# A change to a kernel

A Trainium2 kernel in raw Bass. Each change is traced through the code before it is run; then its result is given, and at the end why.

## The inputs

From the reference program:

~~~python
D_MODEL = 1024
BATCH = 1
SEQ = 1024
DEPTH = 2
GRID_W = 64
RET_HEADS = 4
RET_DK = 128
RET_DV = 128
RET_CHUNK = 128
NA_HEADS = 8
NA_DH = 64
NA_KH = 8
NA_KW = 16
GQA_HEADS = 8
GQA_KV_HEADS = 2
GQA_DH = 64
Q_BLOCK = 128
ROPE_THETA = 10000.0
RMS_EPS = 1e-6
LN_EPS = 1e-5
RET_W = RET_HEADS * RET_DV
NA_W = NA_HEADS * NA_DH
GQA_W = GQA_HEADS * GQA_DH
GQA_KV_W = GQA_KV_HEADS * GQA_DH
IN_SEGMENTS = (
    ("ret_q", RET_HEADS * RET_DK, False),
    ("ret_k", RET_HEADS * RET_DK, False),
    ("ret_v", RET_W, True),
    ("ret_z", RET_W, False),
    ("na_q", NA_W, False),
    ("na_k", NA_W, False),
    ("na_v", NA_W, True),
    ("na_z", NA_W, False),
    ("gqa_q", GQA_W, False),
    ("gqa_k", GQA_KV_W, False),
    ("gqa_v", GQA_KV_W, True),
    ("gqa_z", GQA_W, False),
    ("gate_a", D_MODEL, False),
    ("gate_b", D_MODEL, False),
    ("gate_c", D_MODEL, False),
)
D_IN = sum(s for _, s, _ in IN_SEGMENTS)
def setup_inputs(seed: int = 0) -> dict:
    key = jax.random.key(seed)
    ks = jax.random.split(key, 16)
    beta = (8.0 * DEPTH) ** -0.25
    x = jax.random.normal(ks[0], (BATCH, SEQ, D_MODEL), jnp.float32)
    seg_keys = jax.random.split(ks[1], len(IN_SEGMENTS))
    parts = [_dense(sk, (DEPTH, D_MODEL, size), D_MODEL, beta if is_v else 1.0)
             for sk, (_, size, is_v) in zip(seg_keys, IN_SEGMENTS)]
    w_in = jnp.concatenate(parts, axis=-1)
    eps = 2.0 ** (-5.0 - jnp.arange(RET_HEADS, dtype=jnp.float32))
    theta0 = jnp.log((1.0 - eps) / eps)
    ret_theta_fwd = theta0[None] + 0.1 * jax.random.normal(ks[2], (DEPTH, RET_HEADS), jnp.float32)
    ret_theta_bwd = theta0[None] + 0.1 * jax.random.normal(ks[3], (DEPTH, RET_HEADS), jnp.float32)
    ret_gn_gain = 1.0 + 0.02 * jax.random.normal(ks[4], (DEPTH, RET_W), jnp.float32)
    na_rpb = 0.02 * jax.random.normal(ks[5], (DEPTH, NA_HEADS, 2 * NA_KH - 1, 2 * NA_KW - 1), jnp.float32)
    gqa_q_norm = 1.0 + 0.02 * jax.random.normal(ks[6], (DEPTH, GQA_DH), jnp.float32)
    gqa_k_norm = 1.0 + 0.02 * jax.random.normal(ks[7], (DEPTH, GQA_DH), jnp.float32)
    w_branch_a = _dense(ks[8], (DEPTH, RET_W, D_MODEL), RET_W, beta)
    w_branch_b = _dense(ks[9], (DEPTH, NA_W, D_MODEL), NA_W, beta)
    w_branch_c = _dense(ks[10], (DEPTH, GQA_W, D_MODEL), GQA_W, beta)
    w_out = _dense(ks[11], (DEPTH, D_MODEL, D_MODEL), D_MODEL, beta)
    ln_gain = 1.0 + 0.02 * jax.random.normal(ks[12], (DEPTH, D_MODEL), jnp.float32)
    ln_bias = 0.02 * jax.random.normal(ks[13], (DEPTH, D_MODEL), jnp.float32)
    return {"x": x, "w_in": w_in, "ret_theta_fwd": ret_theta_fwd, "ret_theta_bwd": ret_theta_bwd,
            "ret_gn_gain": ret_gn_gain, "na_rpb": na_rpb, "gqa_q_norm": gqa_q_norm,
            "gqa_k_norm": gqa_k_norm, "w_branch_a": w_branch_a, "w_branch_b": w_branch_b,
            "w_branch_c": w_branch_c, "w_out": w_out, "ln_gain": ln_gain, "ln_bias": ln_bias}
def setup_inputs(seed=0):
    import zlib
    import numpy as np
    out = dict(_drawn_inputs(seed))
    spreads = {}
    factors = {'ret_theta_fwd': 22.408,
     'ret_gn_gain': 21.75,
     'na_rpb': 36.422,
     'gqa_q_norm': 8.0,
     'gqa_k_norm': 8.0,
     'w_branch_b': 8.0,
     'w_branch_c': 8.0}
    for name, (base, spread) in spreads.items():
        noise = np.random.default_rng([zlib.crc32(name.encode()), seed]).standard_normal(out[name].shape)
        drawn = base * np.exp(spread * noise) if base else spread * noise
        out[name] = __import__('jax').numpy.asarray(drawn.astype(out[name].dtype))
    for name, factor in factors.items():
        out[name] = (out[name] * factor).astype(out[name].dtype)
    return out
~~~

## The kernel

This version passes the check below. Parts that the changes do not touch are left out, as marked.

~~~python
import math
from contextlib import ExitStack
import concourse.bass as bass
from concourse import mybir
F32 = mybir.dt.float32
F32R = mybir.dt.float32r
BF16 = mybir.dt.bfloat16
ALU = mybir.AluOpType
ACT = mybir.ActivationFunctionType
AX = mybir.AxisListType
P = 128
BANK = 512
D_MODEL, SEQ, DEPTH = 1024, 1024, 2
NT = SEQ // P
NF = D_MODEL // P
GRID_W, NA_KH, NA_KW, NA_HEADS, DH = 64, 8, 16, 8, 64
RET_HEADS, DK, CHUNK = 4, 128, 128
KV_HEADS = 2
BR = 512
NB = BR // P
RPB_H, RPB_W = 2 * NA_KH - 1, 2 * NA_KW - 1
PAD_W = 2 * GRID_W - 1
REL_ROWS = 14
NEG = -1.0e30
ALPHA = (2.0 * DEPTH) ** 0.25
LN_EPS, RMS_EPS = 1e-5, 1e-6
RING = 4
RAW = 3
# ... lines 29 to 33 left out
BLOCKS = []
def _block(name, weight, col, ncol, kt, reader):
    BLOCKS.append((name, weight, col, ncol, kt, reader))
def _project(*names):
    for n in names:
        _block(n, "w_in", COL[n], 256 if n == "ckv" else 512, NF, "act")
def _merge(gate, wb):
    for f in range(2):
        _block(f"{gate}{f}", "w_in", COL[gate] + f * BANK, BANK, NF, "act")
        _block(f"{wb}{f}", wb, f * BANK, BANK, NB, "dve")
# ... lines 44 to 51 left out
INDEX = {b[0]: i for i, b in enumerate(BLOCKS)}
CHUNKS = [(i, k) for i, b in enumerate(BLOCKS) for k in range(b[4])]
FIRST_CHUNK = [sum(b[4] for b in BLOCKS[:i]) for i in range(len(BLOCKS) + 1)]
def reads_before(block, reader):
    return 8 * sum(b[5] == reader for b in BLOCKS[:block])
BRANCH = (("nz", "gb", "w_b"), ("rz", "ga", "w_a"), ("cz", "gc", "w_c"))
TURN_O, TURN_Y, TURN_X = (0, 8, 16), 24, 32
TURNS = 40
AFTER_TURN = {"gb0": TURN_O[0], "ga0": TURN_O[1], "gc0": TURN_O[2], "out0": TURN_Y}
SPILLED = 16 * NT
X_PIECES = 6
TURN_LAG = 2
def na_keys(qt):
    i = qt
    first = min(max(2 * i - NA_KH // 2, 0), SEQ // GRID_W - NA_KH)
    rows = NA_KH + (1 if 2 <= i <= NT - 3 else 0)
    return first * GRID_W, rows * GRID_W, first - 2 * i + NA_KH - 1 - 1
class Steps:
    def __init__(self, eng, sem):
        self.eng, self.sem, self.n = eng, sem, 0
    def done(self, ins):
        self.n += 1
        ins.then_inc(self.sem, 1)
    def wait(self):
        self.eng.wait_ge(self.sem, self.n)
def hybrid_encoder(nc, x, w_in, theta_f, theta_b, gn_gain, rpb, q_norm, k_norm, w_a, w_b, w_c, w_out,
                   ln_g, ln_b, c_ident, c_rope, c_axial, c_pos, c_edge, c_band, out):
    ysum = nc.dram_tensor("ysum", (SEQ, D_MODEL), F32, kind="Internal").ap()
    skew = nc.dram_tensor("skew", (NA_HEADS * RPB_H, GRID_W * PAD_W), F32, kind="Internal").ap()
# ... lines 81 to 85 left out
    with ExitStack() as ctx:
        def sb(name, shape, dt=F32):
            return ctx.enter_context(nc.sbuf_tensor(name, shape, dt))
        def sem(name):
            return ctx.enter_context(nc.semaphore(name))
        xT_hi = sb("xT_hi", [P, NF, SEQ], F32R)
        xT_lo = sb("xT_lo", [P, NF, SEQ], F32R)
        oT = sb("oT", [P, 2, NB, SEQ], F32R)
        w_hi = sb("w_hi", [P, RING, BANK], F32R)
        w_lo = sb("w_lo", [P, RING, BANK], F32R)
# ... lines 96 to 101 left out
        ps = ctx.enter_context(nc.psum_tensor("ps", [P, 8 * BANK], F32))
        def bank(u, n=1):
            return ps[:, u * BANK:(u + n) * BANK]
        LEN = NB * SEQ
        buf_a = work[:, 0:LEN].rearrange("p (c s) -> p c s", c=NB)
        buf_b = work[:, LEN:2 * LEN].rearrange("p (c s) -> p c s", c=NB)
        buf_c = work[:, 2 * LEN:3 * LEN].rearrange("p (c s) -> p c s", c=NB)
        REST = 3 * LEN
        def rest(a, n):
            return work[:, REST + a:REST + a + n]
        def rowtile(buf, t):
            return buf[:, :, t * P:(t + 1) * P]
        def heads64(buf, t):
            return rowtile(buf, t).rearrange("p c (g d) -> p c g d", d=DH)
        used = [0]
        def take(n):
            used[0] += n
            return small[:, used[0] - n:used[0]]
# ... lines 120 to 139 left out
        def outer_bank(c):
            return bank(4 + 2 * (c % 2), 2).rearrange("p (h w e) -> p h w e", h=RET_HEADS, w=2)
# ... lines 142 to 151 left out
        w_ready = sem("w_ready")
        w_used = sem("w_used")
        bank_full = sem("bank_full")
        read_act = sem("read_act")
        read_dve = sem("read_dve")
        turned = [sem(f"turn_{k}") for k in ("full", "hi", "lo")]
        turn_full, turn_hi, turn_lo = turned
        gated = sem("gated")
        y_part = sem("y_part")
        y_spilled = sem("y_spilled")
        yprev_landed = sem("yprev_landed")
        bias_landed = sem("bias_landed")
        bias_made = sem("bias_made")
        attn = []
        for a in ("na", "gqa"):
            attn.append({k: sem(f"{a}_{k}") for k in (
                "s_full", "neg_max", "p_ready", "pt_full", "pt_act", "pt_dve", "pv_done", "o_norm", "q_staged")})
        ret_consts = sem("ret_consts")
        dec_dve = sem("dec_dve")
        dec_act = sem("dec_act")
        qk_roped = sem("qk_roped")
        v_weighted = sem("v_weighted")
        kv_full = sem("kv_full")
        kvf_read = sem("kvf_read")
        kvb_read = sem("kvb_read")
# ... lines 177 to 195 left out
        ln_var = sem("ln_var")
        ln_rstd = sem("ln_rstd")
        ln_shift = sem("ln_shift")
        ln_unit = sem("ln_unit")
        ln_scaled = sem("ln_scaled")
        ln_done = sem("ln_done")
        x_stored = sem("x_stored")
        act_step = sem("act_step")
        dve_step = sem("dve_step")
        pool_step = sem("pool_step")
        layer_end = sem("layer_end")
        per_layer = (w_landed + [pad_made, rpb_landed, skew_stored, w_ready, w_used, bank_full, read_act, read_dve, turn_full, turn_hi,
                     turn_lo, gated, y_part, y_spilled, yprev_landed, bias_landed, bias_made]
                     + [s for d in attn for s in d.values()]
                     + [ret_consts, dec_dve, dec_act, qk_roped, v_weighted, kv_full, kvf_read, kvb_read, states_made,
                        rt_full, rt_read, rs_full, rs_ready, ro_full, ro_copied, rx_read, gn_var, gn_rstd,
                        gain_landed, gqa_consts, ss_made, rms_made, kst_made, kt_full, kt_read, xres_landed,
                        lnp_landed, ln_var, ln_rstd, ln_shift, ln_unit, ln_scaled, ln_done, x_stored, act_step, dve_step, pool_step, layer_end])
        bias_tab = rest(0, NA_HEADS * REL_ROWS * GRID_W).rearrange("p (h j c) -> p h j c", h=NA_HEADS, j=REL_ROWS)
        na_p = [rest(7168, 576), rest(7744, 576)]
        na_pt = [rest(8320, BANK), rest(8832, BANK)]
        na_pt_tail = [rest(9344, P), rest(9472, P)]
        band = na_pt[0][:, 0:GRID_W]
        st_all = rest(0, 14 * BANK).rearrange("p (c h e) -> p c h e", c=14, h=RET_HEADS)
        rope_tmp = [rest(0, BANK), rest(BANK, BANK)]
        rope = rest(7168, 1024).rearrange("p (t w d) -> p t w d", t=NT, w=2)
        v_w = [rest(7168 + 1024 * s, 1024).rearrange("p (w h e) -> p w h e", w=2, h=RET_HEADS) for s in range(2)]
        kT = [rest(7168 + 1024 * s, BANK).rearrange("p (h i) -> p h i", h=RET_HEADS) for s in range(2)]
        qT = [rest(7680 + 1024 * s, BANK).rearrange("p (h i) -> p h i", h=RET_HEADS) for s in range(2)]
        pos = rest(9216, 256)
        decay_mat = rest(9472, BANK)
        gain_row = rest(7168, BANK)
        group_stats = rest(0, NT * RET_HEADS * 6).rearrange("p (c h k) -> p c h k", c=NT, h=RET_HEADS)
        g_p = [rest(0, 1024), rest(1024, 1024)]
        g_pt = [rest(2048, 1024), rest(3072, 1024)]
        q_stage = [rest(4096 + 1024 * s, 1024).rearrange("p (h w d) -> p h w d", h=8, w=2) for s in range(2)]
# ... lines 232 to 242 left out
        def _(pe):
            def product(b, after_tile=None):
                name, _, _, ncol, kt, _ = BLOCKS[b]
                by_channel = name in ("nq", "nk")
                for k in range(kt):
                    n = FIRST_CHUNK[b] + k
                    pe.wait_ge(w_ready, n + 1)
                    s = n % RING
                    for u in range(8):
# ... lines 252 to 271 left out
                        if k == kt - 1:
                            mm.then_inc(bank_full, 1)
                            if after_tile:
                                after_tile(u)
                    if k < kt - 1:
                        mm.then_inc(w_used, 1)
            def banks_read(b):
                if reads_before(b, "act"):
                    pe.wait_ge(read_act, reads_before(b, "act"))
                if reads_before(b, "dve"):
                    pe.wait_ge(read_dve, reads_before(b, "dve"))
            def bank_free(b, u):
                name = BLOCKS[b][0]
                if name in ("nq", "nz", "rz"):
                    return
                if name in AFTER_TURN:
                    pe.wait_ge(turn_lo, AFTER_TURN[name] + 5 + u // 2)
                    return
                prev = BLOCKS[b - 1]
                which = read_act if prev[5] == "act" else read_dve
                pe.wait_ge(which, reads_before(b - 1, prev[5]) + u + 1)
            def turn_tile(t, first, width, dst, source, signals=turned):
                for f in range(width):
                    mm = pe.transpose(dst[:, f * P:(f + 1) * P], source(t, f), ident[:])
                mm.then_inc(signals[0], 1)
            def turn(first, width, source_ready, source, bank_read=None, signals=turned):
                for t in range(NT):
                    source_ready(t)
                    if t >= 4:
                        pe.wait_ge(signals[2], first + t - 3)
                    elif bank_read:
                        pe.wait_ge(bank_read[0], bank_read[1] + 2 * t + 2)
                    turn_tile(t, first, width, bank(2 * (t % 4), 2), source, signals)
            def branch_end(m):
                z, gate, wb = BRANCH[m]
                if m < 2:
                    product(INDEX[z])
                turn(TURN_O[m], NB, lambda t: pe.wait_ge(gated, 8 * m + t + 1), lambda t, f: buf_a[:, f, t * P:(t + 1) * P],
                     (read_act, reads_before(INDEX[z], "act")) if m < 2 else None)
                for f in range(2):
                    product(INDEX[f"{gate}{f}"])
                    product(INDEX[f"{wb}{f}"])
            def last_product():
                b = INDEX["out1"]
                base = reads_before(b, "dve")
                for t in range(NT):
                    pe.wait_ge(read_dve, base - 8 + t + 1 if t < 4 else base + t - 3)
                    for k in range(NF):
                        if t == 0:
                            pe.wait_ge(w_ready, FIRST_CHUNK[b] + k + 1)
                        hi, lo = xT_hi[:, k, t * P:(t + 1) * P], xT_lo[:, k, t * P:(t + 1) * P]
                        pe.matmul(bank(t % 4), hi, out_w[:, 0, k], start=k == 0, stop=False)
                        pe.matmul(bank(t % 4), hi, out_w[:, 1, k], start=False, stop=False)
                        mm = pe.matmul(bank(t % 4), lo, out_w[:, 0, k], start=False, stop=k == NF - 1)
                    mm.then_inc(bank_full, 1)
                    if t >= TURN_LAG:
                        turn_next_x(t - TURN_LAG)
                for t in range(NT - TURN_LAG, NT):
                    turn_next_x(t)
            def turn_next_x(t):
                if t == 0:
                    pe.wait_ge(read_dve, reads_before(INDEX["out1"], "dve"))
                pe.wait_ge(ln_done, t + 1)
                if t >= 2:
                    pe.wait_ge(turn_lo, TURN_X + t - 1)
                turn_tile(t, TURN_X, NF, bank(4 + 2 * (t % 2), 2), lambda t, f: x_res[:, t, f * P:(f + 1) * P])
            def attention(a, scores, n_keys, v_tile, before_pv):
                sig = attn[a]
                events = [0]
                turned_at = {}
                def s_step(i):
                    scores(i)
                def t_step(i):
                    pe.wait_ge(sig["p_ready"], i + 1)
                    if events[0]:
                        pe.wait_ge(sig["pt_act"], events[0])
                        pe.wait_ge(sig["pt_dve"], events[0])
                    probs = (na_p, g_p)[a][i % 2]
                    n = n_keys(i)
                    for j in range((n + P - 1) // P):
                        w = min(P, n - j * P)
                        mm = pe.transpose(bank(4, 2)[0:w, j * P:(j + 1) * P], probs[:, j * P:j * P + w], ident[:])
                    mm.then_inc(sig["pt_full"], 1)
                    events[0] += 1
                    turned_at[i] = events[0]
                def q_step(qt):
                    pe.wait_ge(sig["q_staged"], qt + 1)
                    if events[0]:
                        pe.wait_ge(sig["pt_act"], events[0])
                        pe.wait_ge(sig["pt_dve"], events[0])
                    for h in range(8):
                        mm = pe.transpose(bank(4, 2)[:, h * P:(h + 1) * P],
                                          q_stage[qt % 2][:, h].rearrange("p w d -> p (w d)"), ident[:])
                    mm.then_inc(sig["pt_full"], 1)
                    events[0] += 1
                    q_turned[qt] = events[0]
                def v_step(i):
                    qt, h = i // 8, i % 8
                    pe.wait_ge(sig["pt_act"], turned_at[i])
                    pe.wait_ge(sig["pt_dve"], turned_at[i])
                    if h == 0 and qt >= 2:
                        pe.wait_ge(sig["o_norm"], qt - 1)
                    turned = (na_pt, g_pt)[a][i % 2]
                    n = n_keys(i)
                    steps = (n + P - 1) // P
                    for j in range(steps):
                        w = min(P, n - j * P)
                        probs = na_pt_tail[i % 2][0:w] if w < P else turned[:, j * P:(j + 1) * P]
                        mm = pe.matmul(bank(6 + qt % 2)[:, h * DH:(h + 1) * DH], probs, v_tile(i, j)[0:w],
                                       start=j == 0, stop=j == steps - 1)
                    mm.then_inc(sig["pv_done"], 1)
                if a == 1:
                    q_step(0)
                    s_step(0)
                s_step(1)
                for i in range(64):
                    t_step(i)
                    if a == 1 and i % 8 == 4 and i // 8 + 1 < NT:
                        q_step(i // 8 + 1)
                    if i + 2 < 64:
                        s_step(i + 2)
                    if i >= 1:
                        v_step(i - 1)
                v_step(63)
            q_turned = {}
            def start_na(u):
                if u == 4:
                    pe.wait_ge(read_act, reads_before(INDEX["nv"], "act") + 2)
                    na_scores(0)
            def na_scores(i):
                sig, (qt, h) = attn[0], (i // 8, i % 8)
                if i >= 2:
                    pe.wait_ge(sig["neg_max"], i - 1)
                key, n, _ = na_keys(qt)
                dst = bank(2 * (i % 2), 2)
                part = slice(64 * (h % 2), 64 * (h % 2) + 64)
                q = buf_a[part, h // 2, qt * P:(qt + 1) * P]
                k = buf_b[part, h // 2]
                inner = n > BANK
                mm = pe.matmul(dst[:, 0:BANK], q, k[:, key:key + BANK], start=True, stop=not inner)
                if inner:
                    pe.matmul(dst[:, 0:GRID_W], row_pick[:, 1], row_neg[:], start=False, stop=True)
                    pe.matmul(dst[:, BANK:n], q, k[:, key + BANK:key + n], start=True, stop=False)
                    mm = pe.matmul(dst[:, BANK:n], row_pick[:, 0], row_neg[:], start=False, stop=True)
                mm.then_inc(sig["s_full"], 1)
            def gqa_scores(i):
                sig, (qt, h) = attn[1], (i // 8, i % 8)
                if i >= 2:
                    pe.wait_ge(sig["p_ready"], i - 1)
                if h == 0:
                    pe.wait_ge(sig["pt_act"], q_turned[qt])
                    pe.wait_ge(sig["pt_dve"], q_turned[qt])
                q = q_stack[qt % 2][:, h]
                for half in range(2):
                    for w in range(2):
                        mm = pe.matmul(bank(2 * (i % 2) + half), q,
                                       k_stack[:, 2 * (h // 4) + w, half * BANK:(half + 1) * BANK],
                                       start=w == 0, stop=w == 1)
                mm.then_inc(sig["s_full"], 1)
            def retention():
                for c in range(NT):
# ... lines 433 to 439 left out
                    for h in range(RET_HEADS):
                        mm = pe.matmul(dst[:, h], buf_b[:, h, c * P:(c + 1) * P], v_w[c % 2][:, :, h], start=True, stop=True)
                    mm.then_inc(kv_full, 1)
                pe.wait_ge(kvf_read, NT)
                pe.wait_ge(kvb_read, NT)
                turn_chunk(0)
                for c in range(NT):
# ... lines 447 to 452 left out
                    for h in range(RET_HEADS):
                        mm = pe.matmul(bank(2)[:, h * P:(h + 1) * P], k_c[:, h], q_c[:, h], start=True, stop=True)
                    mm.then_inc(rs_full, 1)
                    if c == 0:
                        pe.wait_ge(states_made, 1)
# ... lines 458 to 474 left out
            def turn_chunk(c):
                if c >= 1:
                    pe.wait_ge(rt_read, 2 * c)
                for u, buf in enumerate((buf_b, buf_a)):
                    for h in range(RET_HEADS):
                        mm = pe.transpose(bank(u)[:, h * P:(h + 1) * P], buf[:, h, c * P:(c + 1) * P], ident[:])
                mm.then_inc(rt_full, 1)
# ... lines 482 to 519 left out
        def _(act):
            step = Steps(act, act_step)
            def read_block(name, dst, func=ACT.Copy, scale=1.0):
                b = INDEX[name]
                ncol = BLOCKS[b][3]
                for u in range(8):
                    act.wait_ge(bank_full, 8 * b + u + 1)
                    act.activation(dst(u), bank(u)[:, 0:ncol], func, scale=scale).then_inc(read_act, 1)
            def rows(buf):
                return lambda u: rowtile(buf, u)
            def turn_read(t, first, width, dst, src, signals=turned):
                act.wait_ge(signals[0], first + t + 1)
                for half in range(width // 4):
                    ins = act.activation(dst[:, 4 * half:4 * half + 4, t * P:(t + 1) * P],
                                         src[:, half * BANK:(half + 1) * BANK].rearrange("p (f s) -> p f s", f=4), ACT.Copy)
                ins.then_inc(signals[1], 1)
            def turn_reads(first, width, dst, signals=turned):
                for t in range(NT):
                    turn_read(t, first, width, dst, bank(2 * (t % 4), 2), signals)
            def last_product():
                for t in range(NT + TURN_LAG):
                    if t >= TURN_LAG:
                        turn_read(t - TURN_LAG, TURN_X, NF, xT_hi, bank(4 + 2 * (t % 2), 2))
                    if t < NT:
                        act.wait_ge(ln_shift, t + 1)
                        act.activation(x_res[:, t], x_res[:, t], ACT.Identity, scale=rstd[:, t:t + 1],
                                       bias=sumsq[:, t:t + 1]).then_inc(ln_unit, 1)
            def branch_end(m):
                z, gate, wb = BRANCH[m]
                if m < 2:
                    read_block(z, rows(buf_b), ACT.Silu)
                turn_reads(TURN_O[m], NB, oT[:, 0])
                for f in range(2):
                    b = INDEX[f"{gate}{f}"]
                    for u in range(8):
                        act.wait_ge(bank_full, 8 * b + u + 1)
                        if f == 1:
                            act.wait_ge(y_part, 16 * m + u + 1)
                        act.activation(rowtile(buf_c, u), bank(u), ACT.Sigmoid).then_inc(read_act, 1)
            def attention(a, n_keys):
                sig = attn[a]
                events = [0]
                def exps(i):
                    act.wait_ge(sig["neg_max"], i + 1)
                    if a == 0:
                        src = na_p[i % 2][:, 0:n_keys(i)]
                    else:
                        src = bank(2 * (i % 2), 2)
                        if i >= 2:
                            act.wait_ge(sig["pt_full"], turned_at[i - 2])
                    act.activation((na_p, g_p)[a][i % 2][:, 0:n_keys(i)], src, ACT.Exp, bias=neg_max[:, i % 2:i % 2 + 1],
                                   accum_out=row_sum[:, i:i + 1]).then_inc(sig["p_ready"], 1)
                def q_read(qt):
                    events[0] += 1
                    act.wait_ge(sig["pt_full"], events[0])
                    act.activation(q_stack[qt % 2][:, 0:4], bank(4).rearrange("p (h q) -> p h q", h=4),
                                   ACT.Copy).then_inc(sig["pt_act"], 1)
                turned_at = {}
                if a == 1:
                    q_read(0)
                exps(0)
                exps(1)
                for i in range(64):
                    events[0] += 1
                    turned_at[i] = events[0]
                    act.wait_ge(sig["pt_full"], events[0])
                    if i >= 2:
                        act.wait_ge(sig["pv_done"], i - 1)
                    act.activation((na_pt, g_pt)[a][i % 2][:, 0:BANK], bank(4), ACT.Copy).then_inc(sig["pt_act"], 1)
                    if a == 1 and i % 8 == 4 and i // 8 + 1 < NT:
                        q_read(i // 8 + 1)
                    if i + 2 < 64:
                        exps(i + 2)
            def decays():
                act.wait_ge(dec_dve, 1)
                step.done(act.activation(scratch8[:, 8:16], scratch8[:, 0:8], ACT.Exp, scale=-1.0))
                step.wait()
                act.activation(scratch8[:, 0:8], scratch8[:, 8:16], ACT.Ln, bias=1.0).then_inc(dec_act, 1)
                act.wait_ge(dec_dve, 2)
                act.activation(decay_w, decay_arg, ACT.Exp)
                act.activation(decay_chunk, decay, ACT.Exp, scale=float(CHUNK)).then_inc(dec_act, 1)
            turn_reads(0, NF, xT_hi, first_turn)
            act.dma_start(out[0], x[0]).then_inc(x_copied, 16)
            with act.Fori(0, DEPTH) as layer:
                step.n = 0
                read_block("nq", lambda u: buf_a[:, u // 2, (u % 2) * BANK:(u % 2 + 1) * BANK], scale=DH ** -0.5)
                read_block("nk", lambda u: buf_b[:, u // 2, (u % 2) * BANK:(u % 2 + 1) * BANK])
                act.wait_ge(skew_stored, 64)
                read_block("nv", rows(buf_c))
                attention(0, lambda i: na_keys(i // 8)[1])
                branch_end(0)
                act.wait_ge(y_part, 16)
                read_block("rq", rows(buf_a))
                read_block("rk", rows(buf_b))
                decays()
                read_block("rv", rows(buf_c))
                for c in range(NT):
                    act.wait_ge(kv_full, c + 1)
                    if c >= 1:
                        src = bank(2 * (c % 2), 2).rearrange("p (h w e) -> p h w e", h=RET_HEADS, w=2)
                        if c == 1:
                            act.wait_ge(y_spilled, SPILLED)
                        act.wait_ge(kvf_read, c + 1)
                        act.activation(st_all[:, 6 + c], src[:, :, 1], ACT.Copy).then_inc(kvb_read, 1)
                    else:
                        act.sem_inc(kvb_read, 1)
                act.wait_ge(dec_dve, 3)
                act.activation(decay_mat, decay_mat, ACT.Exp).then_inc(dec_act, 1)
                for c in range(NT + 1):
# ... lines 629 to 636 left out
                    if c >= 1:
                        act.wait_ge(ro_full, c)
                        act.activation(rowtile(buf_a, c - 1), bank(3).rearrange("p (h e) -> p h e", h=RET_HEADS),
                                       ACT.Copy).then_inc(ro_copied, 1)
                branch_end(1)
                act.wait_ge(y_part, 32)
                read_block("cq", rows(buf_a))
                read_block("ckv", lambda u: ckv[:, u])
                read_block("cz", rows(buf_c), ACT.Silu)
                for t in range(NT):
                    act.wait_ge(kt_full, t + 1)
                    act.activation(k_stack[:, :, t * P:(t + 1) * P], bank(t).rearrange("p (g s) -> p g s", g=4),
                                   ACT.Copy).then_inc(kt_read, 1)
                attention(1, lambda i: SEQ)
                branch_end(2)
# ... lines 652 to 656 left out
        def _(dve):
            step = Steps(dve, dve_step)
            def turn_read(t, first, width, dst, hi, src, signals=turned):
                dve.wait_ge(signals[1], first + t + 1)
                for half in range(width // 4):
                    cols = (slice(None), slice(4 * half, 4 * half + 4), slice(t * P, (t + 1) * P))
                    ins = dve.tensor_tensor(dst[cols], src[:, half * BANK:(half + 1) * BANK].rearrange("p (f s) -> p f s", f=4),
                                            hi[cols].bitcast(F32), ALU.subtract)
                ins.then_inc(signals[2], 1)
            def turn_reads(first, width, dst, hi, signals=turned):
                for t in range(NT):
                    turn_read(t, first, width, dst, hi, bank(2 * (t % 4), 2), signals)
# ... lines 669 to 696 left out
            def attention(a, row_max, n_keys, before):
                sig = attn[a]
                events = [0]
                def q_read(qt):
                    events[0] += 1
                    dve.wait_ge(sig["pt_full"], events[0])
                    dve.tensor_copy(q_stack[qt % 2][:, 4:8], bank(5).rearrange("p (h q) -> p h q", h=4))\
                       .then_inc(sig["pt_dve"], 1)
                def normalise(qt):
                    dve.wait_ge(sig["pv_done"], 8 * qt + 8)
                    step.done(dve.reciprocal(inv_sum, row_sum[:, 8 * qt:8 * qt + 8]))
                    step.wait()
                    dve.tensor_tensor(heads64(buf_a, qt), bank(6 + qt % 2).rearrange("p (c g d) -> p c g d", c=4, g=2),
                                      inv_sum.rearrange("p (c g) -> p c g", g=2).unsqueeze(3).to_broadcast([P, 4, 2, DH]),
                                      ALU.mult).then_inc(sig["o_norm"], 1)
                turned_at = {}
                if a == 1:
                    before(0)
                    q_read(0)
                    before(1)
                row_max(0, turned_at)
                row_max(1, turned_at)
                for i in range(64):
                    events[0] += 1
                    turned_at[i] = events[0]
                    dve.wait_ge(sig["pt_full"], events[0])
                    if a == 1:
                        if i >= 2:
                            dve.wait_ge(sig["pv_done"], i - 1)
                        dve.tensor_copy(g_pt[i % 2][:, BANK:2 * BANK], bank(5)).then_inc(sig["pt_dve"], 1)
                    elif n_keys(i) > BANK:
                        if i >= 2:
                            dve.wait_ge(sig["pv_done"], i - 1)
                        dve.tensor_copy(na_pt_tail[i % 2][0:64], bank(5)[0:64, 0:P]).then_inc(sig["pt_dve"], 1)
                    else:
                        dve.sem_inc(sig["pt_dve"], 1)
                    if a == 1 and i % 8 == 4 and i // 8 + 1 < NT:
                        q_read(i // 8 + 1)
                    if i + 2 < 64:
                        row_max(i + 2, turned_at)
                    if i >= 1 and (i - 1) % 8 == 7:
                        normalise((i - 1) // 8)
                    if a == 1 and i >= 5:
                        qt, part = (i + 3) // 8 + 1, (i + 3) % 8
                        if qt < NT:
                            if part < 5:
                                q_parts(qt, part)
                            elif part == 5:
                                stage_q(qt)
                normalise(NT - 1)
            def na_max(i, turned_at):
                sig, (qt, h) = attn[0], (i // 8, i % 8)
                _, n, first = na_keys(qt)
                dve.wait_ge(sig["s_full"], i + 1)
                if i >= 2:
                    dve.wait_ge(sig["pt_full"], turned_at[i - 2])
                bias = bias_tab[:, h, first:first + n // GRID_W].rearrange("p j c -> p (j c)")
                step.done(dve.tensor_tensor_reduce(na_p[i % 2][:, 0:n], bank(2 * (i % 2), 2)[:, 0:n], bias, 1.0, -3.0e38,
                                                   ALU.add, ALU.max, neg_max_raw[:, i % 2:i % 2 + 1]))
                step.wait()
                dve.tensor_scalar(neg_max[:, i % 2:i % 2 + 1], neg_max_raw[:, i % 2:i % 2 + 1], -1.0, None, ALU.mult)\
                   .then_inc(sig["neg_max"], 1)
            neg_max_raw = scratch8[:, 0:2]
            def gqa_max(i, turned_at):
                sig = attn[1]
                dve.wait_ge(sig["s_full"], i + 1)
                if i >= 2:
                    dve.wait_ge(sig["p_ready"], i - 1)
                dve.tensor_reduce(neg_max[:, i % 2:i % 2 + 1], bank(2 * (i % 2), 2), AX.X, ALU.max, negate=True)\
                   .then_inc(sig["neg_max"], 1)
            def rope_tile(buf, t, done):
                xt = rowtile(buf, t).rearrange("p h (w d) -> p h w d", w=2)
                sin = rope[:, t, 1].unsqueeze(1).to_broadcast([P, 4, 64])
                m1 = rope_tmp[0].rearrange("p (h w d) -> p h w d", h=4, w=2)
                m2 = rope_tmp[1].rearrange("p (h w d) -> p h w d", h=4, w=2)
                dve.tensor_tensor(m1, xt, rope[:, t, 0].unsqueeze(1).unsqueeze(1).to_broadcast([P, 4, 2, 64]), ALU.mult)
                dve.tensor_tensor(m2[:, :, 0], xt[:, :, 1], sin, ALU.mult)
                step.done(dve.tensor_tensor(m2[:, :, 1], xt[:, :, 0], sin, ALU.mult))
                step.wait()
                dve.tensor_tensor(xt[:, :, 0], m1[:, :, 0], m2[:, :, 0], ALU.subtract)
                step.done(dve.tensor_tensor(xt[:, :, 1], m1[:, :, 1], m2[:, :, 1], ALU.add))
                step.wait()
# ... lines 779 to 916 left out
            def q_parts(qt, part):
                rms_rope(heads64(buf_a, qt), 8, qt, rstd[:, 8 * qt:8 * qt + 8], qk_gain[:, 0:DH], part)
            def k4(t):
                return ckv[:, t, 0:P].rearrange("p (c g d) -> p c g d", c=1, g=2)
# ... lines 921 to 959 left out
            def stage_q(qt):
                st = q_stage[qt % 2].rearrange("p (c g) w d -> p c g w d", g=2)
                q = heads64(buf_a, qt)
                for g in range(2):
                    ins = dve.tensor_scalar(st[:, :, g, 0].bitcast(F32R), q[:, :, g], DH ** -0.5, None, ALU.mult)
                step.done(ins)
                step.wait()
                for g in range(2):
                    ins = dve.scalar_tensor_tensor(out=st[:, :, g, 1], in0=q[:, :, g], scalar=DH ** -0.5, in1=st[:, :, g, 0],
                                                   op0=ALU.mult, op1=ALU.subtract)
                ins.then_inc(attn[1]["q_staged"], 1)
            def add_residual(t, f):
                b = INDEX[f"out{f}"]
                base = reads_before(b, "dve")
                dve.wait_ge(bank_full, 8 * b + t + 1)
                r = x_res[:, t, f * BANK:(f + 1) * BANK]
                src = bank(t % 4 if f else t)
                dve.scalar_tensor_tensor(out=r, in0=r, scalar=ALPHA, in1=src, op0=ALU.mult, op1=ALU.add)\
                   .then_inc(read_dve, 1)
                dve.wait_ge(read_dve, base + t + 1)
                step.done(dve.bn_stats(ln_stats[:, 12 * t + 6 * f:12 * t + 6 * f + 6], r))
            def last_product():
# ... lines 982 to 985 left out
                for t in range(NT + TURN_LAG):
                    if t < NT:
                        add_residual(t, 1)
                        step.wait()
                        step.done(dve.bn_aggr(moments[:, 2 * t:2 * t + 2], ln_stats[:, 12 * t:12 * t + 12]))
                        step.wait()
                        dve.tensor_scalar(rstd[:, t:t + 1], moments[:, 2 * t + 1:2 * t + 2], LN_EPS, None, ALU.add)\
                           .then_inc(ln_var, 1)
# ... lines 994 to 996 left out
                    if t >= TURN_LAG:
                        turn_read(t - TURN_LAG, TURN_X, NF, xT_lo, xT_hi, bank(4 + 2 * (t % 2), 2))
                    if t < NT:
                        dve.wait_ge(ln_unit, t + 1)
                        dve.tensor_tensor(x_res[:, t], x_res[:, t], ln_rows[:, 0], ALU.mult).then_inc(ln_scaled, 1)
                        if t == NT - 1:
                            dve.wait_ge(ln_scaled, NT)
                            dve.wait_ge(ln_done, NT - 1)
                            dve.tensor_tensor(x_res[:, t], x_res[:, t], ln_rows[:, 1], ALU.add).then_inc(ln_done, 1)
            turn_reads(0, NF, xT_lo, xT_hi, first_turn)
            with dve.Fori(0, DEPTH) as layer:
                step.n = 0
                dve.wait_ge(bias_landed, 16 * 17)
                flat = bias_tab.rearrange("p h j c -> p (h j) c")
                step.done(dve.tensor_tensor(flat, flat, band.unsqueeze(1).to_broadcast([P, NA_HEADS * REL_ROWS, GRID_W]),
                                            ALU.add))
                step.wait()
                attention(0, na_max, lambda i: na_keys(i // 8)[1], None)
                branch_end(0)
                base = reads_before(INDEX["rq"], "act")
                dve.wait_ge(y_spilled, SPILLED)
                retention_prepare()
                for w, buf in ((0, buf_a), (1, buf_b)):
                    for t in range(NT):
                        dve.wait_ge(read_act, base + 8 * w + t + 1)
                        rope_tile(buf, t, False)
                dve.sem_inc(qk_roped, 2 * NT)
                retention()
                branch_end(1)
                dve.wait_ge(y_spilled, 2 * SPILLED)
                gqa_prepare()
                attention(1, gqa_max, lambda i: SEQ, stage_q)
                branch_end(2)
                turn_reads(TURN_Y, NF, xT_lo, xT_hi)
                last_product()
                dve.wait_ge(turn_lo, TURNS)
                dve.sem_inc(layer_end, 1)
                dve.wait_ge(layer_go, layer + 1)
        @block.gpsimd
        def _(pool):
            pool.memset(half_neg, -0.5).then_inc(consts_made, 1)
            pool.memset(row_neg[:], NEG).then_inc(consts_made, 1)
            pool.memset(row_pick[:], 0.0).then_inc(consts_made, 1)
            pool.wait_ge(consts_made, 3)
            pool.memset(row_pick[:, 0, 0:64], 1.0).then_inc(consts_made, 1)
            pool.memset(row_pick[:, 1, 64:P], 1.0).then_inc(consts_made, 1)
            pool.wait_ge(consts_made, 5)
            step = Steps(pool, pool_step)
            def split(first, last):
                for n in range(first, last):
                    s, raw, ncol = n % RING, w_raw[:, n % RAW], BLOCKS[CHUNKS[n][0]][3]
                    pool.wait_ge(w_landed[n % RAW], 16 * (n // RAW + 1))
                    if n >= FIRST_CHUNK[INDEX["out1"]]:
                        hi, lo = (out_w[:, w, CHUNKS[n][1]] for w in range(2))
                    else:
                        hi, lo = w_hi[:, s, 0:ncol], w_lo[:, s, 0:ncol]
                        if n >= RING:
                            wait_used(n - RING)
                    step.done(pool.tensor_scalar(hi, raw[:, 0:ncol], 1.0, 1.0, ALU.mult, ALU.mult))
                    step.wait()
                    pool.tensor_tensor(lo, raw[:, 0:ncol], hi.bitcast(F32), ALU.subtract)\
                        .then_inc(w_ready, 1)
            def wait_used(n):
                b, k = CHUNKS[n]
                if k == BLOCKS[b][4] - 1:
                    pool.wait_ge(bank_full, 8 * b + 8)
                else:
                    pool.wait_ge(w_used, n - b + 1)
            def power(dst, src):
                return pool.tensor_tensor(dst, src, half_neg.to_broadcast(list(src.shape)), ALU.pow)
            with pool.Fori(0, DEPTH) as layer:
                step.n = 0
                pool.memset(bias_pad, NEG).then_inc(pad_made, 1)
                split(0, FIRST_CHUNK[INDEX["rz"]] + 4)
                pool.wait_ge(gn_var, 1)
                power(rstd[:, 0:32], rstd[:, 0:32]).then_inc(gn_rstd, 1)
                split(FIRST_CHUNK[INDEX["rz"]] + 4, FIRST_CHUNK[INDEX["cz"]] + 2)
                pool.wait_ge(ss_made, 1)
                power(rstd[:, 0:64], sumsq[:, 0:64]).then_inc(rms_made, 1)
                split(FIRST_CHUNK[INDEX["cz"]] + 2, FIRST_CHUNK[INDEX["cz"]] + 5)
                pool.wait_ge(ss_made, 2)
                power(rstd[:, 64:80], sumsq[:, 64:80]).then_inc(rms_made, 1)
                split(FIRST_CHUNK[INDEX["cz"]] + 5, len(CHUNKS))
                for t in range(NT):
                    pool.wait_ge(ln_var, t + 1)
                    power(rstd[:, t:t + 1], rstd[:, t:t + 1]).then_inc(ln_rstd, 1)
                    if t < NT - 1:
                        pool.wait_ge(ln_scaled, t + 1)
                        pool.tensor_tensor(x_res[:, t], x_res[:, t], ln_rows[:, 1], ALU.add).then_inc(ln_done, 1)
                pool.sem_inc(layer_end, 1)
                pool.wait_ge(layer_go, layer + 1)
        @block.sync
        def _(sp):
# ... lines 1090 to 1092 left out
            with sp.Fori(0, DEPTH) as layer:
                loaded = [0]
                def load(until):
                    for n in range(loaded[0], min(until, len(CHUNKS))):
                        b, k = CHUNKS[n]
                        _, w, col, ncol, _, _ = BLOCKS[b]
                        if n >= RAW:
                            sp.wait_ge(w_ready, n - RAW + 1)
                        sp.dma_start(w_raw[:, n % RAW, 0:ncol], weights[w][layer, k * P:(k + 1) * P, col:col + ncol])\
                          .then_inc(w_landed[n % RAW], 16)
                    loaded[0] = max(loaded[0], min(until, len(CHUNKS)))
                def at(name):
                    return FIRST_CHUNK[INDEX[name]]
# ... lines 1106 to 1117 left out
                sp.wait_ge(skew_stored, 64)
                sp.dma_start(band, c_band).then_inc(bias_landed, 16)
                for h in range(NA_HEADS):
                    for r in range(2):
# ... lines 1122 to 1126 left out
                AHEAD = RING + RAW
                def spread(*pieces):
                    for piece in pieces:
                        piece()
                        load(loaded[0] + 1)
                def pair(tiles, f, t):
                    return tiles[:, t:t + 2, f * BANK:(f + 1) * BANK]
                def yprev_load(m, f):
                    def piece(t):
                        if f == 0:
                            sp.wait_ge(turn_full, TURN_O[m] + NT)
                            sp.wait_ge(gated, 8 * m + 8)
                        else:
                            sp.wait_ge(y_part, 16 * m + t + 2)
                        yprev = work[:, LEN:2 * LEN].rearrange("p (t n) -> p t n", t=NT)
                        sp.dma_start(yprev[:, t:t + 2], pair(ysum_tiles, f, t)).then_inc(yprev_landed, 16)
                    return [lambda t=t: piece(t) for t in range(0, NT, 2)]
                def spill(m, f):
                    def piece(t):
                        sp.wait_ge(y_part, 16 * m + 8 * f + t + 2)
                        sp.dma_start(pair(ysum_tiles, f, t), pair(rest_x, f, t)).then_inc(y_spilled, 16)
                    return [lambda t=t: piece(t) for t in range(0, NT, 2)]
                def x_load(first, last):
                    sp.dma_start(x_res[:, first:last], out_tiles[:, first:last]).then_inc(xres_landed, 16)
# ... lines 1151 to 1194 left out
_INS = ["x", "w_in", "ret_theta_fwd", "ret_theta_bwd", "ret_gn_gain", "na_rpb", "gqa_q_norm", "gqa_k_norm",
# ... lines 1196 to 1206 left out
    def tiles(a):
        both = np.stack([np.cos(a), np.sin(a)], 1).astype(f)
        return np.ascontiguousarray(both.reshape(NT, P, -1).transpose(1, 0, 2).reshape(P, -1))
# ... lines 1210 to 1220 left out
def kernel(**inputs):
# ... lines 1222 to 1228 left out
    for name, a in given.items():
        arrays[f"in_{name}"] = a
        args.append(nc.dram_tensor(f"in_{name}", a.shape, mybir.dt.from_np(a.dtype), kind="ExternalInput").ap())
    args.append(nc.dram_tensor("out_0", (1, SEQ, D_MODEL), F32, kind="ExternalOutput").ap())
# ... lines 1233 to 1236 left out
~~~

## The check

Each version is built for the chip and then run in the instruction-level simulator with its race detector on. The run must end, and the outputs must be finite and agree with the reference within bounds. A version can fail by a data race, a semaphore race, a deadlock, NaN or inf, wrong values, a read of memory that it has not written, or a refusal by the build. The simulator fills memory that was never written with NaN and refuses most reads of bytes that still belong to an earlier tile.

## Change 1, to the kernel above

~~~diff
--- before.py
+++ after.py
@@ -161,7 +161,7 @@
         y_spilled = sem("y_spilled")
         yprev_landed = sem("yprev_landed")
         bias_landed = sem("bias_landed")
-        bias_made = sem("bias_made")
+        k_split = sem("k_split")
         attn = []
         for a in ("na", "gqa"):
             attn.append({k: sem(f"{a}_{k}") for k in (
@@ -205,7 +205,7 @@
         pool_step = sem("pool_step")
         layer_end = sem("layer_end")
         per_layer = (w_landed + [pad_made, rpb_landed, skew_stored, w_ready, w_used, bank_full, read_act, read_dve, turn_full, turn_hi,
-                     turn_lo, gated, y_part, y_spilled, yprev_landed, bias_landed, bias_made]
+                     turn_lo, gated, y_part, y_spilled, yprev_landed, bias_landed, k_split]
                      + [s for d in attn for s in d.values()]
                      + [ret_consts, dec_dve, dec_act, qk_roped, v_weighted, kv_full, kvf_read, kvb_read, states_made,
                         rt_full, rt_read, rs_full, rs_ready, ro_full, ro_copied, rx_read, gn_var, gn_rstd,
@@ -216,6 +216,9 @@
         na_pt = [rest(8320, BANK), rest(8832, BANK)]
         na_pt_tail = [rest(9344, P), rest(9472, P)]
         band = na_pt[0][:, 0:GRID_W]
+        na_k = [oT[:, h // NB, h % NB] for h in range(NA_HEADS)]
+        na_q = [w[:].rearrange("p (b r) (h q) -> p b (r h) q", b=2, q=P) for w in (w_hi, w_lo)]
+        upper, lower = slice(0, 64), slice(64, P)
         st_all = rest(0, 14 * BANK).rearrange("p (c h e) -> p c h e", c=14, h=RET_HEADS)
         rope_tmp = [rest(0, BANK), rest(BANK, BANK)]
         rope = rest(7168, 1024).rearrange("p (t w d) -> p t w d", t=NT, w=2)
@@ -286,6 +289,9 @@
                     return
                 if name in AFTER_TURN:
                     pe.wait_ge(turn_lo, AFTER_TURN[name] + 5 + u // 2)
+                    return
+                if name == "nv":
+                    pe.wait_ge(k_split, u + 1)
                     return
                 prev = BLOCKS[b - 1]
                 which = read_act if prev[5] == "act" else read_dve
@@ -404,14 +410,17 @@
                     pe.wait_ge(sig["neg_max"], i - 1)
                 key, n, _ = na_keys(qt)
                 dst = bank(2 * (i % 2), 2)
-                part = slice(64 * (h % 2), 64 * (h % 2) + 64)
-                q = buf_a[part, h // 2, qt * P:(qt + 1) * P]
-                k = buf_b[part, h // 2]
+                if h == 0:
+                    pe.wait_ge(sig["q_staged"], qt + 1)
+                def dots(d, a, b, stop):
+                    for w in range(2):
+                        mm = pe.matmul(d, na_q[w][:, qt % 2, h], na_k[h][:, a:b], start=w == 0, stop=stop and w == 1)
+                    return mm
                 inner = n > BANK
-                mm = pe.matmul(dst[:, 0:BANK], q, k[:, key:key + BANK], start=True, stop=not inner)
+                mm = dots(dst[:, 0:BANK], key, key + BANK, not inner)
                 if inner:
                     pe.matmul(dst[:, 0:GRID_W], row_pick[:, 1], row_neg[:], start=False, stop=True)
-                    pe.matmul(dst[:, BANK:n], q, k[:, key + BANK:key + n], start=True, stop=False)
+                    dots(dst[:, BANK:n], key + BANK, key + n, False)
                     mm = pe.matmul(dst[:, BANK:n], row_pick[:, 0], row_neg[:], start=False, stop=True)
                 mm.then_inc(sig["s_full"], 1)
             def gqa_scores(i):
@@ -603,7 +612,12 @@
             with act.Fori(0, DEPTH) as layer:
                 step.n = 0
                 read_block("nq", lambda u: buf_a[:, u // 2, (u % 2) * BANK:(u % 2 + 1) * BANK], scale=DH ** -0.5)
-                read_block("nk", lambda u: buf_b[:, u // 2, (u % 2) * BANK:(u % 2 + 1) * BANK])
+                for u in range(8):
+                    act.wait_ge(bank_full, 8 * INDEX["nk"] + u + 1)
+                    for g, part in enumerate((upper, lower)):
+                        ins = act.activation(na_k[u // 2 * 2 + g][part, (u % 2) * BANK:(u % 2 + 1) * BANK], bank(u)[part],
+                                             ACT.Copy)
+                    ins.then_inc(read_act, 1)
                 act.wait_ge(skew_stored, 64)
                 read_block("nv", rows(buf_c))
                 attention(0, lambda i: na_keys(i // 8)[1])
@@ -1006,6 +1020,14 @@
             turn_reads(0, NF, xT_lo, xT_hi, first_turn)
             with dve.Fori(0, DEPTH) as layer:
                 step.n = 0
+                base = reads_before(INDEX["nk"], "act")
+                for u in range(8):
+                    dve.wait_ge(read_act, base + u + 1)
+                    cols = slice((u % 2) * BANK, (u % 2 + 1) * BANK)
+                    for g, (part, other) in enumerate(((upper, lower), (lower, upper))):
+                        k = na_k[u // 2 * 2 + g]
+                        ins = dve.tensor_tensor(k[other, cols], bank(u)[part], k[part, cols].bitcast(F32), ALU.subtract)
+                    ins.then_inc(k_split, 1)
                 dve.wait_ge(bias_landed, 16 * 17)
                 flat = bias_tab.rearrange("p h j c -> p (h j) c")
                 step.done(dve.tensor_tensor(flat, flat, band.unsqueeze(1).to_broadcast([P, NA_HEADS * REL_ROWS, GRID_W]),
@@ -1062,12 +1084,33 @@
                     pool.wait_ge(bank_full, 8 * b + 8)
                 else:
                     pool.wait_ge(w_used, n - b + 1)
+            def stage_na_q(qt):
+                pool.wait_ge(read_act, reads_before(INDEX["nk"], "act"))
+                q = rowtile(buf_a, qt)
+                hi, lo = (w[:, qt % 2].rearrange("p (c g) q -> p c g q", g=2) for w in na_q)
+                for g, part in enumerate((upper, lower)):
+                    for to in (upper, lower):
+                        ins = pool.tensor_scalar(hi[to, :, g], q[part], 1.0, 1.0, ALU.mult, ALU.mult)
+                step.done(ins)
+                step.wait()
+                for g, part in enumerate((upper, lower)):
+                    for to in (upper, lower):
+                        ins = pool.tensor_tensor(lo[to, :, g], q[part], hi[part, :, g].bitcast(F32), ALU.subtract)
+                ins.then_inc(attn[0]["q_staged"], 1)
             def power(dst, src):
                 return pool.tensor_tensor(dst, src, half_neg.to_broadcast(list(src.shape)), ALU.pow)
             with pool.Fori(0, DEPTH) as layer:
                 step.n = 0
                 pool.memset(bias_pad, NEG).then_inc(pad_made, 1)
-                split(0, FIRST_CHUNK[INDEX["rz"]] + 4)
+                split(0, FIRST_CHUNK[INDEX["nz"]])
+                for qt in range(NT):
+                    if qt < 2:
+                        wait_used(FIRST_CHUNK[INDEX["nz"]] - (3, 1)[qt])
+                    else:
+                        pool.wait_ge(attn[0]["s_full"], 8 * (qt - 1))
+                    stage_na_q(qt)
+                pool.wait_ge(attn[0]["s_full"], 8 * NT)
+                split(FIRST_CHUNK[INDEX["nz"]], FIRST_CHUNK[INDEX["rz"]] + 4)
                 pool.wait_ge(gn_var, 1)
                 power(rstd[:, 0:32], rstd[:, 0:32]).then_inc(gn_rstd, 1)
                 split(FIRST_CHUNK[INDEX["rz"]] + 4, FIRST_CHUNK[INDEX["cz"]] + 2)
~~~

### Trace

1. Hunks in order.
- H1, H2: the semaphore `bias_made` becomes `k_split`, also in `per_layer`.
- H3: new views `na_k` (over `oT`), `na_q` (over `w_hi`, `w_lo`), `upper`, `lower`.
- H4: `bank_free` for "nv" waits on `k_split`, no longer on `read_act`.
- H5: `na_scores` uses two K=128 float32r matmuls per `dots`, banks 0-3, and waits on `q_staged`.
- H6: ScalarE copies the "nk" banks 0-7 into halves of `na_k`.
- H7: VectorE writes remainders into the other halves and increments `k_split`.
- H8: `stage_na_q` on GpSimd writes `na_q` from `buf_a`; the `split` range is cut at "nz".

2. `bias_made`. No printed line increments it or waits on it; the printed VectorE code ends its bias add with `step.wait()`. The sync lines 1122 to 1126 and 1151 to 1194 are left out.

3. Views. `oT` is [128, 2, 4, 1024], so head 5 is `oT[:, 1, 1]`, [128, 1024]. `w_hi` is [128, 4, 512]; with b=2, r=2, h=4, q=128 the view is [128, 2, 8, 128]. Buffer b=0 is ring slots 0-1, b=1 is slots 2-3. No space is added.

4. Values. `read_block("nq")` puts bank u into `buf_a[:, u // 2, ...]`, so chunk c holds head 2c on partitions 0-63 and head 2c+1 on 64-127. For u=0, g=0, ScalarE writes `na_k[0][0:64, 0:512]` and VectorE writes `na_k[0][64:128, 0:512]`. For u=7, g=1: `na_k[7][64:128, 512:1024]` gets hi and `[0:64]` gets lo. The query hi is copied to both halves, so w=0 gives q_hi·(k_hi + k_lo) and w=1 gives q_lo·(k_hi + k_lo). Index (c g) = 2c+g = h agrees. All bytes of both views have a writer.

5. Operand legality. VectorE: `bank(u)[part]` is the single PSUM input and `k[part, cols]` starts on the same partition; only the output moves to `other`, 64 partitions from 0 or 64. GpSimd: `q[part]` and `hi[part, :, g]` are both SBUF and share a start partition, which meets the check the Trainium skill gives under "VectorE: DVE Perf Modes". With `to` different from `part`, GpSimd writes partitions other than those it reads; whether the build permits this, the Trainium skill does not say. This stays open as a possible refusal. The hi-to-lo read crosses cores and is closed by `step.wait()`.

6. PSUM banks for "nk". Can two engines touch bank u together? VectorE has `dve.wait_ge(read_act, base + u + 1)`, so it reads bank u after ScalarE's increment, while ScalarE is on bank u+1. The TensorE overwrite by "nv" waits `k_split >= u + 1`, which implies both reads. `product` is partly left out, including the call of `bank_free`. The count of `read_act` is still 8 for the block, so `reads_before` holds.

7. First read of `na_k`. `start_na` fires at u=4 of the last k of "nv". It needs columns 0-511 of head 0, written at u=0. `bank_free` has by then waited for `k_split` up to 8 on the first k pass, or at least 5, which covers heads 0-3; heads 6-7 are read after the product ends, at `k_split >= 8`. The later write of `oT[:, 0]` by `turn_reads` follows `turn_full`, which TensorE raises after all attention.

8. Ring reuse. Blocks nq, nk, nv have NF = 8 chunks each; the order is in lines 44 to 51, left out, but `start_na`, `bank_free` and the ScalarE program order show "nv" directly before the attention and "nz". Let F = `FIRST_CHUNK["nz"]` = 24. Chunks 20, 21, 22, 23 sit in slots 0, 1, 2, 3.
- qt=0: `wait_used(21)`, b=2, k=5: `w_used >= 21 - 2 + 1 = 20`. Count: 7 + 7 + 6 = 20, so chunks 20 and 21 are consumed. Slots 0-1 are free, and stage 0 depends only on k=5 finishing. `na_scores(0)` at k=7 waits `q_staged >= 1` with no cycle.
- qt=1: `wait_used(23)`, last k: `bank_full >= 24`. This needs TensorE past `na_scores(0)`, which of the stages needs only stage 0. Closed.

9. Middle and last trips. qt=2 waits `s_full >= 8`: scores 0-7 are complete, so buffer 0 is free. `na_scores(16)` waits `q_staged >= 3`. qt=7 waits `s_full >= 48`, scores of qt=5 in buffer 1, and `na_scores(56)` waits `q_staged >= 8`. Before `split` resumes, `s_full >= 64` frees all four slots; `wait_used(20)` to `wait_used(23)` are already met. `buf_a` reads: stage qt reads `rowtile(buf_a, qt)` after `read_act >= 16 / 2 = 8`; `reads_before("nk", "act")` is 8, covering all of nq. `normalise(qt)` overwrites the same columns after `pv_done >= 8qt + 8`, which descends from `q_staged >= qt + 1`. Ordered.

10. What moved with the `split` cut. Before, GpSimd could split chunks 24-27 as soon as chunks 20-23 were used, so `w_ready` reached 28 without any attention progress. Now `w_ready` stops at 24 until `s_full >= 64`. The sync `load` waits `sp.wait_ge(w_ready, n - RAW + 1)`: chunk 26 needs 24 and passes, chunk 27 needs 25 and blocks. So the sync queue can issue only chunks up to 26 before `s_full >= 64`.

11. Does the attention need anything the sync queue issues later? `na_max` needs the bias add, which waits `bias_landed >= 16 * 17`. Right after `sp.wait_ge(skew_stored, 64)` one `band` DMA is printed, then the headers of a loop of 8 × 2 passes whose body is left out; with one DMA in each pass that makes 17 in all. ScalarE waits `skew_stored` before reading "nv", which places the group early, near nq/nk. The printed `AHEAD = RING + RAW` (7) and `spread` are defined after this group, so their run-ahead loads come after the bias DMAs in the queue. A later load such as chunk 27-30 blocks the sync queue until `s_full = 64`, but v is in `buf_c` and the bias is already issued, so the attention reaches its last score and releases it. How many loads are interleaved in lines 1106 to 1126 is left out; a cycle would need chunk 27 issued before the last bias DMA.

12. Neighbours. VectorE now does the eight splits before the bias add; they wait only on `read_act`, fed by TensorE and GpSimd splits below chunk 16, independent of the bias. The `start` flags: `dots` on `dst[:, 0:512]` starts bank 2(i%2), the tail starts the next bank, one start per bank. At the layer boundary `oT` was last read by TensorE matmuls before `layer_end`. `attn[0]["q_staged"]` and `k_split` are both in `per_layer`, and each has one incrementing engine.

13. Weighing. No printed line gives a certain fault. The open points are the GpSimd writes to a shifted partition range (step 5, a refusal would come first) and the sync order (step 11). The riskiest new access is the GpSimd write of `na_q` over live ring slots, closed by `wait_used(FIRST_CHUNK[INDEX["nz"]] - (3, 1)[qt])` and `pool.wait_ge(attn[0]["s_full"], 8 * NT)`. The version is expected to pass.

Verdict before the run: it passes the check (chance of passing: 62 in 100).

### Result

The version failed with a data race.

~~~text
RaceCondition: Serialization hazard (Pool instruction with Q7 core 4 writing SBUF partitions 64-79 then Pool instruction with Q7 core 0 writing SBUF partitions 64-79): the earlier instruction is Pool instruction #59 and engine Pool is only synchronized with Pool instructions through #58 when the current instruction issues; two Q7 cores both reading, or both writing, the same 16 SBUF partitions at the same time can corrupt data and hang the Pool engine (seen on trn2 hardware). Make the Pool engine wait for the earlier instruction's completion before it issues the current one.
Earlier instruction:
I-12095 :  PL TensorTensor wait:S[pool_step]>=24 out=[dt.float32r@w_lo_set+1536:[[2048, 128], [1, 512]]] in=[dt.float32@w_raw_set+1024:[[1536, 128], [1, 512]], dt.float32@w_hi_set+1536:[[2048, 128], [1, 512]]] op=AluOpType.subtract  update:S[w_ready]++1
Current instruction:
I-12099 :  PL TensorScalarPtr out=[dt.float32r@w_hi_set+131072:[[2048, 64], [256, 4], [1, 128]]] in=[dt.float32@work_set:[[22272, 64], [1024, 4], [1, 128]], 1, 1] op0=AluOpType.mult reverse0=False op1=AluOpType.mult reverse1=False apply_transpose=False is_tensor_scalar_addr=False is_scalar_tensor_tensor=False is_tensor_tensor_scan=False negate_second_output=False 
~~~

## Trying a fix

The earlier instruction, #59, is the last `pool.tensor_tensor(lo, ...)` of `split(0, FIRST_CHUNK[INDEX["nz"]])`: it covers 128 partitions, so core 4 writes partitions 64-79. The current one is the second `tensor_scalar` of `stage_na_q(0)`, with `part` = `upper` and `to` = `lower`. Its output offset 131072 is 64 rows of 2048, and cores are counted from that start, so core 0 writes 64-79. `step.wait()` reached only #58. `wait_used(21)` asks for `w_used >= 20` and so proves at most chunk 21 split, not chunk 23. H8 set this off by placing half-range instructions behind full-range ones. Needed is a wait for the last remainder before stage 0, which `w_ready >= 24` gives. The halves use cores 0-3 alike among themselves. The way back is covered: `s_full >= 64` follows `q_staged >= 8`.

~~~diff
--- before.py
+++ after.py
@@ -1104,4 +1104,5 @@
                 pool.memset(bias_pad, NEG).then_inc(pad_made, 1)
                 split(0, FIRST_CHUNK[INDEX["nz"]])
+                pool.wait_ge(w_ready, FIRST_CHUNK[INDEX["nz"]])
                 for qt in range(NT):
                     if qt < 2:
~~~

Chunk 23's remainder raises `w_ready` to 24, and only GpSimd's splits raise it, so the wait ends and #59 is complete before any instruction that starts at partition 64. It waits on nothing that the staging must release, so it adds no cycle, and no count changes. What remains is a fault hidden by this one: the left-out order of sync loads against the bias DMAs, or a left-out user of `oT`. Passing is more likely than not. Chance of passing: 70 in 100.

The patched version passed the check.

The run confirms that waiting for chunk 23's remainder is enough for the reported pair, and that no fault was hidden behind it in the simulator; it was not run on a chip. Nothing left out proved a problem. The block order is left out, but the message bears out F = 24: the last remainder before the staging has `wait:S[pool_step]>=24`, and `split` counts one step for each chunk. The patch cures the fault. It gives up only the overlap of stage 0's first writes with that remainder. The printed code shows no other place to mend.

## Why change 1 failed

The message states the rule that decides: two Q7 cores must not both write, or both read, the same 16 partitions at once, even at disjoint bytes, as here (`w_lo` against `w_hi`). The Trainium skill, "GPSIMD Engine Reference", says consecutive Pool instructions are no barrier between cores.

Before the change, no wait followed a chunk's remainder in `split` either, but input and output both spanned partitions 0-127, so each core kept its own 16.

The trace in hindsight. Step 5 saw that "GpSimd writes partitions other than those it reads" and kept it only as "a possible refusal"; the build accepted it. It placed a crossing on the hi-to-lo read, which has none: `hi[part, :, g]` was written by the instruction with `to` equal to `part`, from the start partition that the remainder reads. Step 12 went through VectorE and TensorE and never visited the GpSimd queue, where `stage_na_q(0)` follows the split of chunk 23. Steps 8 and 13 took free ring slots as enough; `wait_used` there orders the writes against TensorE's reads of chunk 21 and says nothing of chunk 23's remainder.

The four instructions of one pass over `g` and `to` need no wait among themselves: they write disjoint bytes, none reads what another of them writes, and each operand starts at 0 or 64 and spans 64 partitions, so the same core meets the same group each time, and the patched version passed without such waits.

The counts of step 8 hold. The sync order of step 11 is unchanged in the patched version and did not deadlock in the simulator.

To carry over. When a change adds or moves a GpSimd instruction with an operand that starts on another partition than those of its neighbours in the Pool queue, work out which Q7 core touches each group of 16 partitions in it and in them. Check for a completion wait wherever two cores both read or both write one group, even when the bytes are disjoint, and wherever one core writes bytes that another reads.
